# A change to a kernel

A Trainium2 kernel in Tile for eight cores. Each change is traced through the code before it is run; then its result is given, and at the end why.

## The inputs

From the reference program:

~~~python
D_MODEL = 1024
BATCH = 1
SEQ = 1024
DEPTH = 1
GRID_W = 64
CTX_LEN = 256
HEAD_DIM = 64
ATTN_HEADS = 8
ATTN_KV_HEADS = 2
GQA_GROUP = ATTN_HEADS // ATTN_KV_HEADS
RET_HEADS = 8
ATTN_WIDTH = ATTN_HEADS * HEAD_DIM
KV_WIDTH = ATTN_KV_HEADS * HEAD_DIM
RET_WIDTH = RET_HEADS * HEAD_DIM
MIX_WIDTH = ATTN_WIDTH + RET_WIDTH
IN_PROJ_WIDTH = ATTN_WIDTH + 2 * KV_WIDTH + 4 * RET_WIDTH
SPLITS = (ATTN_WIDTH, ATTN_WIDTH + KV_WIDTH, ATTN_WIDTH + 2 * KV_WIDTH,
          ATTN_WIDTH + 2 * KV_WIDTH + RET_WIDTH, ATTN_WIDTH + 2 * KV_WIDTH + 2 * RET_WIDTH,
          ATTN_WIDTH + 2 * KV_WIDTH + 3 * RET_WIDTH)
FFN_HIDDEN = -(-8 * D_MODEL // (3 * 256)) * 256
N_MOD = 6
QBLOCK = 128
RET_CHUNK = 128
ROPE_BASE = 10000.0
ATTN_SCALE = HEAD_DIM ** -0.5
EPS = 1e-6
kernel_name = 'hybrid_gqa_retention_dit_block'
_drawn_inputs = setup_float32
def setup_float32(seed: int = 0) -> dict:
    key = jax.random.key(0)
    ks = jax.random.split(key, 18)
    D = D_MODEL
    nrm = lambda k, shape: jax.random.normal(k, shape, jnp.float32)
    w = lambda k, shape, fan_in, g=1.0: nrm(k, shape) * (g * fan_in ** -0.5)
    gain = lambda k, shape: 1.0 + 0.05 * nrm(k, shape)
    gammas = 1.0 - 2.0 ** (-5.0 - jnp.arange(RET_HEADS, dtype=jnp.float32))
    base = jnp.log(-jnp.log(gammas))
    return {
        'x': nrm(ks[0], (BATCH, SEQ, D)),
        'c': nrm(ks[1], (BATCH, D)),
        'ctx': nrm(ks[2], (BATCH, CTX_LEN, D)),
        'c_ctx': nrm(ks[3], (D,)),
        'w_mod': w(ks[4], (DEPTH, D, N_MOD * D), D, 0.5),
        'b_mod': 0.02 * nrm(ks[5], (DEPTH, N_MOD * D)),
        'g_pre_mix': gain(ks[6], (DEPTH, D)),
        'g_post_mix': gain(ks[7], (DEPTH, D)),
        'g_pre_ffn': gain(ks[8], (DEPTH, D)),
        'g_post_ffn': gain(ks[9], (DEPTH, D)),
        'w_in': w(ks[10], (DEPTH, D, IN_PROJ_WIDTH), D),
        'q_norm_g': gain(ks[11], (DEPTH, HEAD_DIM)),
        'k_norm_g': gain(ks[12], (DEPTH, HEAD_DIM)),
        'ret_decay_fwd': base + 0.1 * nrm(ks[13], (DEPTH, RET_HEADS)),
        'ret_decay_bwd': base + 0.1 * nrm(ks[14], (DEPTH, RET_HEADS)),
        'w_out': w(ks[15], (DEPTH, MIX_WIDTH, D), MIX_WIDTH),
        'w_ffn_in': w(ks[16], (DEPTH, D, 2 * FFN_HIDDEN), D),
        'w_ffn_out': w(ks[17], (DEPTH, FFN_HIDDEN, D), FFN_HIDDEN),
    }
def setup_float32(seed=0):
    import zlib
    import numpy as np
    out = dict(_drawn_inputs(seed))
    spreads = {}
    factors = {'g_post_mix': 3.746,
     'g_pre_ffn': 2.991,
     'g_post_ffn': 3.8,
     'q_norm_g': 8.0,
     'k_norm_g': 8.0}
    for name, (base, spread) in spreads.items():
        noise = np.random.default_rng([zlib.crc32(name.encode()), seed]).standard_normal(out[name].shape)
        drawn = base * np.exp(spread * noise) if base else spread * noise
        out[name] = __import__('jax').numpy.asarray(drawn.astype(out[name].dtype))
    for name, factor in factors.items():
        out[name] = (out[name] * factor).astype(out[name].dtype)
    return out
def setup_inputs():
    return {k: jnp.asarray(v).astype(jnp.bfloat16) for k, v in setup_float32(0).items()}
~~~

## The kernel

This version passes the check below. Parts that the changes do not touch are left out, as marked.

~~~python
import numpy as np
import concourse.bass as bass
from concourse import mybir
from concourse.libnrt import PhysicalAddress, get_dma_mask_from_physical, logical_to_physical_core_id
BF = mybir.dt.bfloat16
H16 = mybir.dt.float16
F32 = mybir.dt.float32
ACT = mybir.ActivationFunctionType
OP = mybir.AluOpType
AX = mybir.AxisListType
ET = mybir.EngineType
EPS = 1e-6
D = 1024
HID = 2816
ALL = [list(range(8))]
DEPTH = 3
WBUFS = 18
def input_shard_spec():
    eight = ("core_a", "core_b", "hbm")
    return {
        "x": (None, eight, None),
        "c": (None, eight),
        "c_ctx": (eight,),
        "w_mod": (None, eight, None),
    }
# ... lines 26 to 38 left out
def kernel(tc, ins, outs):
    nc = tc.nc
    V, S, G, T = nc.vector, nc.scalar, nc.gpsimd, nc.tensor
# ... lines 42 to 50 left out
    ):
        n = [0]
        def sb(shape, dt, name, tag=None):
            return cp.tile(shape, dt, name=name, tag=tag or name)
        def tmp(shape, dt, tag, bufs=2):
            n[0] += 1
            return kp.tile(shape, dt, name=f"{tag}_{n[0]}", tag=tag, bufs=bufs)
        def psB(shape=(128, 512), dt=F32, hint="psB"):
            n[0] += 1
            return pp.tile(list(shape), dt, name=f"{hint}{n[0]}", tag="B", bufs=8)
        modr = sb([128, 8, 32], F32, "modr")
        modr2 = sb([128, 8, 32], F32, "modr2")
        KX = sb([128, 8, 256], H16, "KX")
        VX = sb([128, 8, 130], BF, "VX")
# ... lines 65 to 74 left out
        ):
            sems = list(cc.sems)
            def bcast(dst, src, repeat=None, rearrange=None):
                s = sems.pop(0)
                kw = dict(repeat=repeat) if repeat else dict(rearrange=rearrange)
                inc = cc.remote_dma_broadcast_einops(dst, src, remote_sem=s, **kw)
                cc.wait_inc(s, inc, acquire=[dst])
            issued = []
            def dep(d, on, why):
                tc.add_manual_dep(d.ins, on.ins.name, mybir.DependencyInfo(mybir.DependencyClass.Sync, mybir.DependencyReason.DATA), reason=why)
            def wload(dst, src, after=None):
                d = nc.sync.dma_start(out=dst, in_=src)
                if len(issued) >= DEPTH:
                    dep(d, issued[-DEPTH], "pace the weight stream")
                if after is not None:
                    dep(d, after, "behind an exchange")
                issued.append(d)
            def wtile():
                n[0] += 1
                return wp.tile([128, 2048], BF, name=f"w{n[0]}", tag="w")
            def wpiece(src, after=None):
                t = wtile()
                wload(t[:].rearrange("p (k n) -> p k n", k=src.shape[1]) if len(src.shape) == 3 else t[:], src, after)
                return t
            def wblock(src, c0, after=None):
                return [wpiece(src[:, 4 * h:4 * h + 4, c0:c0 + 512], after if h == 0 else None) for h in range(2)]
            wmod = ins["w_mod"][0]
            win = ins["w_in"][0].rearrange("(k p) n -> p k n", p=128)
            wo = ins["w_out"][0].rearrange("(k p) n -> p k n", p=128)
            crow = sb([1, 2, 128], BF, "crow")
# ... lines 105 to 112 left out
            S.dma_start(out=vecs[48:56, :], in_=ins["g_pre_mix"][0].rearrange("(r q) -> r q", q=128))
            wm1 = wpiece(wmod[:, 0:2048])
            xt = sb([128, D], BF, "xt")
            nc.sync.dma_start(out=xt[:], in_=ins["x"][0])
# ... lines 117 to 119 left out
            def load_kv(hf, after=None):
                wload(w_kv[0][:, 1024 * hf:1024 * hf + 1024].rearrange("p (k n) -> p k n", k=4), win[:, 4 * hf:4 * hf + 4, 512:768], after)
            load_kv(0)
            pid = nc.gpsimd.partition_id()
# ... lines 124 to 127 left out
            KC = sb([128, 2, 256], H16, "KC")
            QT = sb([128, 8, 128], H16, "QT")
            vpay = sb([128, 2, 65], BF, "vpay")
            VC = sb([128, 2, 2, 65], BF, "VC")
            one2 = float(np.array([1, 1], np.float16).view(np.float32)[0])
            def f32v(ap):
                return ap.rearrange("p a b -> p (a b)").bitcast(F32)
# ... lines 135 to 139 left out
            V.memset(VC[:, :, :, 64:65], 1.0)
            epst = sb([128, 1], F32, "epst")
            V.memset(epst[:], EPS)
            onet = sb([128, 1], F32, "onet")
            V.memset(onet[:], 1.0)
            ln8 = sb([128, 1], F32, "ln8")
            V.memset(ln8[:], float(np.log(0.125)))
            ident = tab[:, 0:128]
            identh = sb([128, 128], H16, "identh")
            def warm(ps, count):
                for _ in range(count):
                    T.matmul(ps[:, 0:512], ident, xt[:, 0:512], start=True, stop=True, skip_group_check=True)
            def rstd(ss, width, dt=F32):
                r = tmp([128, width], dt, f"rstd{width}{dt}", bufs=4)
                m = tmp([128, width], F32, f"ms{width}", bufs=4)
                S.activation(m[:], ss, ACT.Ln, bias=epst[:])
                S.activation(r[:], m[:], ACT.Exp, scale=-0.5)
                return r
            def sumsq(src, s):
                junk = tmp([128, D], BF, "junk", bufs=1)
                S.activation(junk[:, 0:src.shape[-1]], src, ACT.Square, scale=1.0 / 32, accum_out=s)
            ccol = psB([128, 2])
            for v in range(2):
                T.matmul(ccol[:, v:v + 1], crow[:, v, :], oneb[:], start=(v == 0), stop=True, skip_group_check=True)
            csil = sb([128, 2], BF, "csil")
            ce = sb([128, 2], F32, "ce")
            S.activation(ce[:], ccol[:], ACT.Exp, scale=-1.0)
            S.dma_start(out=dec[:, 0:8], in_=ins["ret_decay_fwd"][0].partition_broadcast(128))
            S.dma_start(out=dec[:, 8:16], in_=ins["ret_decay_bwd"][0].partition_broadcast(128))
            V.tensor_scalar(ce[:], ce[:], 1.0, None, OP.add)
            V.reciprocal(ce[:], ce[:])
            V.tensor_tensor(csil[:], ce[:], ccol[:], OP.mult)
            psm = psB([128, 16, 2])
            for b in range(16):
                gate = T.matmul(psm[:, b, :], wm1[:, b * 128:(b + 1) * 128], csil[:], start=(b == 0), stop=True, skip_group_check=True)
            def spin1(count):
                wsp = psB(hint="wm")
                for _ in range(count):
                    T.matmul(wsp[:], wm1[:, 0:128], wm1[:, 0:512], start=True, stop=True, skip_group_check=True)
            spin1(2)
            vT = sb([128, 80], F32, "vT")
            ptv = psB([128, 56], BF)
            T.transpose(ptv[:], vecs[:], tab[0:56, 0:56])
            spin1(3)
            mod1 = sb([128, 32], F32, "mod1")
            V.tensor_copy(mod1[:], psm[:].rearrange("p a b -> p (a b)"))
            bcast(modr[:], mod1[:], repeat="R p f -> S p R f")
            G.dma_start(out=dec[:, 16:17], in_=ins["ret_decay_fwd"][0, bass.ds(pid, 1)].partition_broadcast(128))
            G.dma_start(out=dec[:, 17:18], in_=ins["ret_decay_bwd"][0, bass.ds(pid, 1)].partition_broadcast(128))
            load_kv(1, gate)
            w_qa = [wpiece(win[:, 0:4, 0:512]), wtile()]
            for k in (4, 6):
                wload(w_qa[1][:, 512 * (k - 4):512 * (k - 2)].rearrange("p (k n) -> p k n", k=2), win[:, k:k + 2, 0:512])
            w_kr = [wpiece(win[:, 0:4, 1280:1792])]
            ct = sb([128, 2, D], BF, "ct", tag="s4a")
            wload(ct[:], ins["ctx"][0].rearrange("(t p) d -> p t d", p=128))
            for i, g in enumerate(("g_post_mix", "g_pre_ffn", "g_post_ffn")):
                nc.sync.dma_start(out=vecs2[8 * i:8 * i + 8, :], in_=ins[g][0].rearrange("(r q) -> r q", q=128))
            lns = sb([128, 1], F32, "lns")
            xsc = sb([128, 1], F32, "xsc")
            xsi = sb([128, 1], F32, "xsi")
            xts = sb([128, D], H16, "xts")
            def xhat(src):
                s = sb([128, 2], F32, "sx")
                sumsq(src[:, 0:512], s[:, 0:1])
                jx = tmp([128, 512], F32, "sl")
                V.tensor_tensor_reduce(jx[:], src[:, 512:1024], src[:, 512:1024], 1.0 / D, EPS, OP.mult, OP.add, s[:, 1:2])
                V.tensor_copy(identh[:], ident)
                S.activation(vT[:, 0:56], ptv[:], ACT.Copy)
                m = tmp([128, 1], F32, "ms1", bufs=4)
                r = tmp([128, 1], F32, "rstd1", bufs=4)
                S.activation(m[:], s[:, 0:1], ACT.Ln, bias=s[:, 1:2])
                S.activation(r[:], m[:], ACT.Exp, scale=-0.5)
                xh = tmp([128, D], H16, "xh", bufs=3)
                V.tensor_scalar(xh[:], src, r[:], None, OP.mult)
                G.tensor_scalar(lns[:], m[:], -0.5, 0.0, OP.mult, OP.min)
                return xh
            def transposes(xh):
                pt = psB([128, 8, 128], H16)
                for k in range(8):
                    T.transpose(pt[:, k, :], xh[:, k * 128:(k + 1) * 128], identh[:])
                return pt
            xh = xhat(xt[:])
            lg = sb([128, 18], F32, "lg")
            wk = sb([128, 8, 2], F32, "wk")
            wq = sb([128, 8, 2], F32, "wq")
            wc = sb([128, 2, 2], F32, "wc")
            gam = sb([128, 1], F32, "gam")
            A1 = sb([128, 8, 128], F32, "A1", tag="s4b")
            A2 = sb([128, 8, 128], F32, "A2", tag="s4c")
            posc = sb([128, 8], F32, "posc")
            ropeb = sb([128, 2, 128], BF, "ropeb")
            b3 = lambda ap, m: ap.unsqueeze(m).to_broadcast([128, 8, 128])
            G.tensor_copy(posc[:], tab[:, 384:392])
            G.tensor_copy(ropeb[:, 0, :], ropet[:])
            G.tensor_scalar(ropeb[:, 1, :], ropet[:], 0.125, None, OP.mult)
            S.activation(lg[:, 0:16], dec[:, 0:16], ACT.Exp)
            G.tensor_tensor(A1[:], b3(tab[:, 128:256], 1), b3(lg[:, 0:8], 2), OP.mult)
            G.tensor_tensor(A2[:], b3(tab[:, 256:384], 1), b3(lg[:, 8:16], 2), OP.mult)
            ptx = [psB([128, 5, 128], H16) for _ in range(2)]
            for k in range(8):
                T.transpose(ptx[k // 5][:, k % 5, :], xh[:, k * 128:(k + 1) * 128], identh[:])
            m1 = sb([128, 2, 8, 2], F32, "m1")
            V.tensor_reduce(m1[:].rearrange("p a k v -> p (a k v)"), modr[:].rearrange("p r f -> p f r"), AX.X, OP.add)
            V.tensor_tensor(m1[:].rearrange("p a k v -> p (a k) v"), m1[:].rearrange("p a k v -> p (a k) v"),
                            vT[:, 0:16].unsqueeze(2).to_broadcast([128, 16, 2]), OP.add)
            Am = sb([128, 8, 2], F32, "Am")
            V.scalar_tensor_tensor(Am[:], m1[:, 1], 1.0, vT[:, 48:56].unsqueeze(2).to_broadcast([128, 8, 2]), OP.add, OP.mult)
            hT = sb([128, 8, 128], H16, "hT", tag="s2b")
            for k in range(8):
                if k < 5:
                    V.tensor_scalar(hT[:, k, :], ptx[0][:, k, :], Am[:, k, 0:1], m1[:, 0, k, 0:1], OP.mult, OP.add)
                else:
                    S.activation(hT[:, k, :], ptx[1][:, k - 5, :], ACT.Identity, scale=Am[:, k, 0:1], bias=m1[:, 0, k, 0:1])
            for d in range(2):
                S.activation(wk[:, :, d], lg[:, 8 * d:8 * d + 8], ACT.Exp, scale=posc[:, d:d + 1])
                S.activation(wq[:, :, d], lg[:, 8 * d:8 * d + 8], ACT.Exp, scale=posc[:, 6 + d:7 + d])
            Cq, Sq, Ck, Sk = (sb([128, 64], H16, f"rt{i}") for i in range(4))
            def rope_tab(Ct, St, o):
                V.tensor_tensor(Ct[:], ropet[:, 0:64], gqk[:, o:o + 64], OP.mult)
                V.tensor_tensor(St[:, 0:32], ropet[:, 64:96], gqk[:, o + 32:o + 64], OP.mult)
                V.tensor_tensor(St[:, 32:64], ropet[:, 96:128], gqk[:, o:o + 32], OP.mult)
            crs = []
            csum = {}
            def ctx_sq(t):
                csum[t] = tmp([128, 1], F32, "ss", bufs=4)
                sumsq(ct[:, t, :], csum[t][:])
            def ctx_rstd(t):
                crs.append(rstd(csum[t][:], 1))
            def ctx_hat(t):
                xh = tmp([128, D], H16, "xh", bufs=3)
                V.tensor_scalar(xh[:], ct[:, t, :], crs[t][:], None, OP.mult)
                ch.append(xh)
# ... lines 273 to 278 left out
            def proj(w, ncol, lhs=None, ks=range(8)):
                ps = psB([128, 512], hint="proj")
                for k in ks:
                    if len(w) == 2:
                        r = w[k // 4][:, (k % 4) * 512:(k % 4) * 512 + 512]
                    else:
                        r = w[0][:, k * 256:(k + 1) * 256]
                    T.matmul(ps[:, 0:ncol], hT[:, k, :] if lhs is None else lhs(k), r, start=(k == ks[0]), stop=(k == ks[-1]))
                return ps
            def heads(ap):
                return ap.rearrange("p (h e) -> p h e", e=64)
            def squares(ps, H):
                sq = tmp([128, H, 64], F32, f"sq{H}", bufs=1 if H > 2 else 3)
                S.activation(sq[:], ps, ACT.Square, scale=0.125)
                return sq
            def head_ss(sq, H):
                ss = tmp([128, H], F32, f"ssh{H}", bufs=4)
                V.tensor_reduce(ss[:], sq[:], AX.X, OP.add)
                return ss
            def rope(dst, src, Ct, St, H, dt, tag, E=V, mid=None):
                t1 = tmp([128, H, 64], dt, f"{tag}1", bufs=1)
                t2 = tmp([128, H, 64], dt, f"{tag}2", bufs=1)
                E.tensor_tensor(t1[:], src, Ct.unsqueeze(1).to_broadcast([128, H, 64]), OP.mult)
                if mid:
                    mid()
                for h in range(2):
                    E.tensor_tensor(t2[:, :, 32 * h:32 * h + 32], src[:, :, 32 - 32 * h:64 - 32 * h],
                                    St[:, 32 * h:32 * h + 32].unsqueeze(1).to_broadcast([128, H, 32]), OP.mult)
                E.tensor_tensor(dst, t1[:], t2[:], OP.add)
            def spin(count):
                warm(psB(hint="wm"), count)
# ... lines 310 to 312 left out
            kraw = tmp([128, 2, 64], H16, "kraw")
            S.activation(kraw[:], heads(pk[:, 0:128]), ACT.Copy)
            ss = head_ss(sq, 2)
            r = rstd(ss[:], 2)
# ... lines 317 to 322 left out
            def q_mm(ks):
                for k in ks:
                    T.matmul(pq[:], hT[:, k, :], w_qa[k // 4][:, (k % 4) * 512:(k % 4) * 512 + 512], start=(k == 0), stop=(k == 7))
# ... lines 326 to 330 left out
            qraw = tmp([128, 8, 64], H16, "qraw", bufs=1)
            g_q = S.activation(qraw[:], heads(pq[:]), ACT.Copy)
            kpay = sb([64, 256], H16, "kpay")
            V.tensor_copy(kpay[:], kps[:].rearrange("p a b -> p (a b)"))
            bcast(KX[0:64], kpay[:], repeat="R p f -> S p R f")
            bcast(VX[:], vpay[:].rearrange("p a b -> p (a b)"), repeat="R p f -> S p R f")
            w_kr.append(wpiece(win[:, 4:8, 1280:1792], g_q))
            w_vr = wblock(win, 1792)
            w_qr = wblock(win, 768)
            w_gr = wblock(win, 2304)
            wm2 = [wpiece(wmod[:, 2048 * (1 + i):2048 * (2 + i)]) for i in range(2)]
            gates = {}
            w_o = [wblock(wo, 0)]
# ... lines 344 to 354 left out
            S.activation(xsc[:], lns[:], ACT.Exp)
            S.activation(xsi[:], lns[:], ACT.Exp, scale=-1.0)
            S.activation(lg[:, 16:18], dec[:, 16:18], ACT.Exp)
            for d in range(2):
                S.activation(gam[64 * d:64 * d + 64, :], lg[64 * d:64 * d + 64, 16 + d:17 + d], ACT.Exp, scale=-128.0)
            for d in range(2):
                for t in range(2):
                    S.activation(wc[:, d, t:t + 1], lg[:, 16 + d:17 + d], ACT.Exp, scale=posc[:, 2 + 2 * d + t:3 + 2 * d + t], bias=ln8[:])
            gz = sb([128, 64, 8], F32, "gz")
            G.memset(gz[:, :, 0:1], 0.0)
            G.tensor_copy(gz[:, :, 1:8], gam[:].unsqueeze(2).to_broadcast([128, 64, 7]))
            G.tensor_scalar(xts[:], xt[:], xsc[:], None, OP.mult)
            qrope = tmp([128, 8, 64], H16, "qrope", bufs=1)
            rope(qrope[:], qraw[:], Cq[:], Sq[:], 8, H16, "rq")
            qn = tmp([128, 8, 64], H16, "qn", bufs=1)
            V.tensor_tensor(qn[:], qrope[:], rq[:].unsqueeze(2).to_broadcast([128, 8, 64]), OP.mult)
            hcp = [None, None]
            def ctx_T(t):
                for k in range(8):
                    if t == 0 and k % 4 == 0:
                        hcp[k // 4] = psB([128, 4, 2, 128], H16)
                    T.transpose(hcp[k // 4][:, k % 4, t, :], ch[t][:, k * 128:(k + 1) * 128], identh[:])
            ctx_hat(0)
            def context_h():
                for k in (0, 4, 1, 5, 2, 6, 3, 7):
                    src = hcp[k // 4][:, k % 4].rearrange("p t q -> p (t q)")
                    if k >= 4:
                        S.activation(hcT[:, k, :], src, ACT.Identity, scale=Am[:, k, 1:2], bias=m1[:, 0, k, 1:2])
                    else:
                        V.tensor_scalar(hcT[:, k, :], src, Am[:, k, 1:2], m1[:, 0, k, 1:2], OP.mult, OP.add)
            mask = sb([128, 8, 128], BF, "mask")
            krr = sb([128, 8, 64], BF, "krr")
            kd = sb([128, 8, 2, 64], BF, "kd", tag="s2c")
            vr = sb([128, 8, 64], BF, "vr")
            krw = tmp([128, 8, 64], BF, "krw", bufs=1)
            def ret_k(pkr):
                S.activation(krw[:], heads(pkr[:]), ACT.Copy)
                rope(krr[:], krw[:], ropeb[:, 1, 0:64], ropeb[:, 1, 64:128], 8, BF, "rr", E=G)
                for d in range(2):
                    G.tensor_tensor(kd[:, :, d, :], krr[:], wk[:, :, d:d + 1].to_broadcast([128, 8, 64]), OP.mult)
            vrw = tmp([128, 8, 64], BF, "vrw", bufs=1)
            vsum = tmp([128, 8], F32, "vsum", bufs=1)
            def steps(w, done):
                box = []
                def step(k):
                    if k == 0:
                        box.append(psB(hint="proj"))
                    T.matmul(box[0][:], hT[:, k, :], w[k // 4][:, (k % 4) * 512:(k % 4) * 512 + 512], start=(k == 0), stop=(k == 7))
                    if k == 7:
                        done(box[0])
                return [lambda k=k: step(k) for k in range(8)]
            spin(3)
            pid_pe = nc.tensor.partition_id()
            spin(3)
            sk = steps(w_kr, ret_k)
            for f in sk[0:4]:
                f()
            for hf in range(2):
                pt = psB([64, 4, 128], H16)
                for h in range(4):
                    T.transpose(pt[:, h, :], qn[:, 4 * hf + h, :], identh[:])
                V.tensor_copy(QT[0:64, 4 * hf:4 * hf + 4], pt[:])
            E1 = tmp([128, 8, 128], BF, "xh", bufs=3)
            def mask_sum():
                V.tensor_tensor(mask[:], E1[:], ident.unsqueeze(1).to_broadcast([128, 8, 128]), OP.add)
            def ret_v(pvr):
                S.activation(vrw[:], heads(pvr[:]), ACT.Copy)
            def ret_vc():
                V.tensor_reduce(vsum[:], vrw[:], AX.X, OP.add)
                V.tensor_scalar(vsum[:], vsum[:], 1.0 / 64, None, OP.mult)
                G.tensor_tensor(vr[:], vrw[:], vsum[:].unsqueeze(2).to_broadcast([128, 8, 64]), OP.subtract)
            KXv = KX[:].rearrange("p r (v t) -> p r v t", v=2)
            mx3 = sb([128, 8, 3], F32, "mx3")
            mxn = sb([128, 8], H16, "mxn")
            def score_x(h, bs=(0, 1)):
                for b in bs:
                    ps = psB(hint="S")
                    T.matmul(ps[:], QT[:, h, :], KXv[:, 4 * b:4 * b + 4, h // 4, :], start=True, stop=True)
                    V.tensor_reduce(mx3[:, h, b:b + 1], ps[:], AX.X, OP.max)
            def score_c(h2):
                ps = psB([128, 2, 256], hint="SC")
                for u in range(2):
                    h = 2 * h2 + u
                    T.matmul(ps[:, u, :], QT[:, h, :], KC[:, h // 4, :], start=(u == 0), stop=True, skip_group_check=True)
                V.tensor_reduce(mx3[:, 2 * h2:2 * h2 + 2, 2], ps[:], AX.X, OP.max)
            def row_max(kv):
                hs = slice(4 * kv, 4 * kv + 4)
                mm = tmp([128, 4], F32, "mm")
                V.tensor_reduce(mm[:], mx3[:, hs, :], AX.X, OP.max)
                V.tensor_scalar(mxn[:, hs], mm[:], -1.0, None, OP.mult)
            def max_row(kv):
                hs = slice(4 * kv, 4 * kv + 4)
                pm = psB([128, 4, 128], hint="pm")
                for u in range(4):
                    T.matmul(pm[64:65, u, :], mxn[:, 4 * kv + u:4 * kv + u + 1], identh[:], start=(u == 0), stop=True, skip_group_check=True)
                gates["mr"] = S.activation(QT[64:65, hs, :], pm[64:65], ACT.Copy)
            mixT = sb([128, 8, 128], BF, "mixT")
            att = sb([128, 8, 64], BF, "att")
            def attend(kv, lag, fill):
                hs = slice(4 * kv, 4 * kv + 4)
                po = psB([128, 4, 65], hint="po")
                pts = {}
                for kt in range(10 + lag):
                    if kt < 10:
                        ps = psB([128, 512], hint="ST")
                        kl = KC[:, kv, kt * 128:(kt + 1) * 128] if kt < 2 else KXv[:, kt - 2, kv, :]
                        T.matmul(ps[:], kl, QT[:, hs, :], start=True, stop=True)
                        PT = tmp([128, 4, 128], BF, "PT", bufs=7)
                        S.activation(PT[:], ps[:].rearrange("p (h q) -> p h q", h=4), ACT.Exp)
                        pts[kt] = PT
                    for f in fill.get(kt, ()):
                        f()
                    if kt >= lag:
                        j = kt - lag
                        vv = VC[:, j, kv, :] if j < 2 else VX[:, j - 2, 65 * kv:65 * kv + 65]
                        for u in range(4):
                            T.matmul(po[:, u, :], pts[j][:, u, :], vv, start=(j == 0 and u == 0), stop=(j == 9), skip_group_check=True)
                return po
            def att_norm(kv, po):
                hs = slice(4 * kv, 4 * kv + 4)
                rs = tmp([128, 4, 1], F32, "rs")
                V.reciprocal(rs[:], po[:, :, 64:65])
                V.tensor_tensor(att[:, hs, :], po[:, :, 0:64], rs[:].to_broadcast([128, 4, 64]), OP.mult)
            def att_T(kv):
                pt = psB([128, 2, 128], BF)
                for j in range(2):
                    T.transpose(pt[:, j, :], att[:, 4 * kv + 2 * j:4 * kv + 2 * j + 2, :].rearrange("p a b -> p (a b)"), ident)
                S.activation(mixT[:, 2 * kv:2 * kv + 2, :], pt[:], ACT.Copy)
            knc = []
            def ctx_kv(t):
                pc = proj(w_kv, 256, lambda k, t=t: hcT[:, k, t * 128:(t + 1) * 128])
                cps[t] = (pc, squares(heads(pc[:, 0:128]), 2))
            cps = {}
            css = sb([128, 2, 2], F32, "css")
            kc1 = sb([128, 2, 2, 64], H16, "kc1")
            knc = sb([128, 4, 64], H16, "knc")
            def ctx_ss(t):
                V.tensor_reduce(css[:, t, :], cps[t][1][:], AX.X, OP.add)
            def ctx_kn():
                r = rstd(css[:].rearrange("p t h -> p (t h)"), 4)
                for t in range(2):
                    V.tensor_tensor(kc1[:, t], heads(cps[t][0][:, 0:128]), r[:, 2 * t:2 * t + 2].unsqueeze(2).to_broadcast([128, 2, 64]), OP.mult)
                V.tensor_tensor(knc[:], kc1[:].rearrange("p t h e -> p (t h) e"), gkh[:].unsqueeze(1).to_broadcast([128, 4, 64]), OP.mult)
            def ctx_v(t):
                S.activation(VC[:, t, :, 0:64], heads(cps[t][0][:, 128:256]), ACT.Copy)
            def ctx_kT():
                pt = psB([64, 2, 2, 128], H16)
                for t in range(2):
                    for h in range(2):
                        T.transpose(pt[:, h, t, :], knc[:, 2 * t + h, :], identh[:])
                S.activation(KC[0:64], pt[:].rearrange("p h t q -> p h (t q)"), ACT.Copy)
            kdc = sb([128, 2, 2, 64], BF, "kdc")
            vrc = sb([128, 2, 64], BF, "vrc")
            vcs = sb([128, 2], F32, "vcs")
            stf = sb([128, 64, 8], F32, "stf", tag="s2e")
            stb = sb([128, 8, 64], BF, "stb")
            def own_proj(t, between={}):
                po = psB([128, 128])
                for k in range(8):
                    if k in between:
                        between[k]()
                    for i, w in enumerate((w_kr, w_vr)):
                        T.matmul(po[:, 64 * i:64 * i + 64], hcT[:, k, t * 128:(t + 1) * 128], w[k // 4][:, bass.ds(pid_pe * 64 + (k % 4) * 512, 64)],
                                 start=(k == 0 and i == 0), stop=(k == 7), skip_group_check=True)
                for d in range(2):
                    S.activation(kdc[:, t, d, :], po[:, 0:64], ACT.Copy, scale=wc[:, d, t:t + 1])
                ops_[t] = po
            ops_ = {}
            def own_v(t):
                po = ops_[t]
                V.tensor_reduce(vcs[:, t:t + 1], po[:, 64:128], AX.X, OP.add)
                V.tensor_scalar(vcs[:, t:t + 1], vcs[:, t:t + 1], 1.0 / 64, None, OP.mult)
                V.tensor_scalar(vrc[:, t, :], po[:, 64:128], vcs[:, t:t + 1], None, OP.subtract)
            def own_state():
                st0 = psB([128, 64])
                for t in range(2):
                    T.matmul(st0[:], kdc[:, t].rearrange("p a b -> p (a b)"), vrc[:, t, :], start=(t == 0), stop=(t == 1))
                S.activation(KVs[:, :, 0], st0[:], ACT.Copy)
            def send_kv():
                pkv = psB([128, 8, 64])
                for h in range(8):
                    T.matmul(pkv[:, h, :], kd[:, h].rearrange("p a b -> p (a b)"), vr[:, h, :], start=(h == 0), stop=True, skip_group_check=True)
                kvs = sb([128, 8, 64], BF, "kvs")
                gates["kv"] = S.activation(kvs[:], pkv[:], ACT.Copy)
                bcast(KVr[:], kvs[:], rearrange="R p S f -> S p R f")
            KVs = sb([128, 64, 8], F32, "KVs")
            def load_wo():
                w_o[1].append(wpiece(wo[:, 4:8, 512:1024], gates["kv"]))
            def order_kv():
                G.tensor_copy(KVs[64:128, :, 1:8], KVr[64:128, ::-1, :][:, 0:7, :].rearrange("p c e -> p e c"))
            def order_kv0():
                S.activation(KVs[0:64, :, 1:8], KVr[0:64, 0:7, :].rearrange("p c e -> p e c"), ACT.Copy)
            def scan():
                f = lambda t: t[:].rearrange("p e c -> p (e c)")
                V.tensor_tensor_scan(f(stf), f(gz), f(KVs), 0.0, OP.mult, OP.add)
            def scan_send():
                gates["st"] = S.activation(stb[0:64], stf[0:64].rearrange("p e c -> p c e"), ACT.Copy)
                G.tensor_copy(stb[64:128], stf[64:128].rearrange("p e c -> p c e")[:, ::-1, :])
                bcast(STr[:], stb[:], rearrange="R p S f -> S p R f")
            qrr = sb([128, 8, 64], BF, "qrr")
            qq = sb([128, 8, 2, 64], BF, "qq", tag="s2c")
            kT = sb([128, 4, 128], BF, "kTr")
            qT = sb([128, 4, 128], BF, "qTr")
            qdT = sb([128, 8, 128], BF, "qdT")
            inn = sb([128, 2, 4, 128], BF, "inn")
            mod2 = sb([128, 32], F32, "mod2")
            gs = sb([128, 512], F32, "gs")
            def ret_q(pqr):
                qrw = tmp([128, 8, 64], BF, "krw", bufs=1)
                S.activation(qrw[:], heads(pqr[:]), ACT.Copy)
                rope(qrr[:], qrw[:], ropeb[:, 0, 0:64], ropeb[:, 0, 64:128], 8, BF, "rr", E=G, mid=order_kv)
            def ret_qq():
                for d, E in ((0, V), (1, G)):
                    E.tensor_tensor(qq[:, :, d, :], qrr[:], wq[:, :, d:d + 1].to_broadcast([128, 8, 64]), OP.mult)
            def mod_2():
                psm = psB([128, 32])
                for b in range(32):
                    T.matmul(psm[:, b:b + 1], wm2[b // 16][:, (b % 16) * 128:(b % 16) * 128 + 128], csil[:, 0:1], start=(b == 0), stop=True, skip_group_check=True)
                S.activation(mod2[:], psm[:], ACT.Copy)
                bcast(modr2[:], mod2[:], repeat="R p f -> S p R f")
            th = tmp([128, 512], F32, "sl")
            gp = []
            def gate_p(pg):
                gp.append(pg)
                V.tensor_scalar(th[:], pg[:], -80.0, None, OP.max)
            gate_s = [lambda: S.activation(th[:], th[:], ACT.Exp, scale=-1.0),
                      lambda: S.activation(th[:], th[:], ACT.Ln, bias=onet[:]),
                      lambda: S.activation(th[:], th[:], ACT.Exp, scale=-1.0)]
            def gate_m():
                V.tensor_tensor(gs[:], th[:], gp[0][:], OP.mult)
            def ret_kT():
                pt = psB([128, 4, 128], BF)
                for j in range(4):
                    T.transpose(pt[:, j, :], krr[:, 2 * j:2 * j + 2, :].rearrange("p a b -> p (a b)"), ident)
                S.activation(kT[:], pt[:], ACT.Copy)
            def ret_qT():
                pt = psB([128, 4, 128], BF)
                for j in range(4):
                    T.transpose(pt[:, j, :], qrr[:, 2 * j:2 * j + 2, :].rearrange("p a b -> p (a b)"), ident)
                V.tensor_copy(qT[:], pt[:])
            def ret_qdT():
                pt = psB([128, 8, 128], BF)
                for h in range(8):
                    T.transpose(pt[:, h, :], qq[:, h].rearrange("p a b -> p (a b)"), ident)
                V.tensor_copy(qdT[:], pt[:])
            def inner(par):
                pi = psB([128, 4, 128])
                rows = slice(64 * par, 64 * par + 64)
                for j in range(4):
                    T.matmul(pi[:, j, :], kT[rows, j, :], qT[rows, j, :], start=(j == 0), stop=True, skip_group_check=True)
                V.tensor_tensor(inn[:, par], pi[:], mask[:].rearrange("p (j t) q -> p t j q", t=2)[:, par], OP.mult)
            m2 = sb([128, 32], F32, "m2")
            gmf = sb([128, 2, 8], BF, "gmf")
            Af = sb([128, 8], F32, "Af")
            def vecs2_T():
                ptv2 = psB([128, 24], BF)
                T.transpose(ptv2[:], vecs2[:], tab[0:24, 0:24])
                S.activation(vT[:, 56:80], ptv2[:], ACT.Copy)
            def mod_2sum():
                V.tensor_reduce(m2[:], modr2[:].rearrange("p r f -> p f r"), AX.X, OP.add)
                V.tensor_tensor(m2[:], m2[:], vT[:, 16:48], OP.add)
                V.tensor_tensor(gmf[:, 0, :], m2[:, 0:8], vT[:, 56:64], OP.mult)
                V.tensor_tensor(gmf[:, 1, :], m2[:, 24:32], vT[:, 72:80], OP.mult)
                V.scalar_tensor_tensor(Af[:], m2[:, 16:24], 1.0, vT[:, 64:72], OP.add, OP.mult)
            def grow_mm(g):
                r = []
                for b in range(2):
                    ps = psB(hint="gr")
                    r.append(ps)
                    for k in range(4):
                        T.matmul(ps[:, 128 * k:128 * k + 128], gmf[:, g, 4 * b + k:4 * b + k + 1].to_broadcast([128, 128]), ident, start=(k == 0), stop=True, skip_group_check=True)
                return r
            def grow_ev(g, r, bs=(0, 1)):
                if len(Grow) == g:
                    Grow.append(sb([128, D], BF, f"Grow{g}"))
                for b in bs:
                    V.tensor_copy(Grow[g][:, 512 * b:512 * b + 512], r[b][:])
            def grow(g):
                grow_ev(g, grow_mm(g))
            Grow = []
            prs = {}
            def ret_out():
                pr = psB([128, 8, 64])
                prs[0] = pr
                for h in range(8):
                    T.matmul(pr[:, h, :], inn[:, h % 2, h // 2, :], vr[:, h, :], start=(h == 0), stop=False, skip_group_check=True)
                for h in range(8):
                    T.matmul(pr[:, h, :], qdT[:, h, :], STr[:, h, :], start=False, stop=True, skip_group_check=True)
                prs[1] = squares(pr[:], 8)
            def run(*fs):
                for f in fs:
                    f()
            def sx(h, b):
                return lambda: score_x(h, (b,))
            ctx_T(0)
            ctx_hat(1)
            run(sx(0, 0))
            ctx_T(1)
            run(sx(0, 1))
            context_h()
            S.activation(E1[:], A1[:], ACT.Exp, scale=-1.0)
            run(sx(1, 0))
            run(sx(1, 1), sx(2, 0), *sk[4:8])
            ctx_kv(0)
            ctx_ss(0)
            run(sx(2, 1))
            ctx_kv(1)
            ctx_ss(1)
            sv = steps(w_vr, ret_v)
            run(sx(3, 0))
            ctx_kn()
            run(*sv[0:4])
            run(sx(3, 1))
            run(*sv[4:6])
            ctx_v(0)
            ctx_v(1)
            ctx_kT()
            run(*sv[6:8])
            score_c(0)
            score_c(1)
            row_max(0)
            sq_ = steps(w_qr, ret_q)
            own_proj(0, {2: sq_[0], 5: sq_[1]})
            max_row(0)
            w_o.append([wpiece(wo[:, 0:4, 512:1024], gates["mr"])])
            own_proj(1)
            ret_vc()
            mask_sum()
            sg = steps(w_gr, gate_p)
            ln = lambda *f: list(f)
            po0 = attend(0, 5, {
                0: ln(lambda: own_v(0), sx(4, 0), *sq_[2:4]),
                1: ln(lambda: own_v(1), sx(4, 1), *sq_[4:6]),
                2: ln(send_kv, load_wo, sx(5, 0), *sq_[6:8]),
                3: ln(sx(5, 1), own_state, sx(6, 0)),
                4: ln(ret_kT, sx(6, 1), order_kv0),
                5: ln(sx(7, 0), sx(7, 1)),
                6: ln(scan, lambda: score_c(2), sg[0]),
                7: ln(scan_send, lambda: score_c(3), lambda: row_max(1), *sg[1:3]),
                8: ln(ret_qq, vecs2_T, *sg[3:6]),
                9: ln(ret_qT, *sg[6:8]),
                10: ln(lambda: max_row(1), gate_s[0]),
                11: ln(gate_s[1], mod_2),
                12: ln(gate_s[2], lambda: inner(0)),
                13: ln(lambda: inner(1)),
            })
            att_norm(0, po0)
            pm = []
            first_mm = [(0, 0), (0, 0), (0, 0)]
            cols = [(0, 512), (512, 896), (896, 1024)]
            def out_mm(half, g, ks):
                a, e = cols[g]
                if len(pm) == g:
                    pm.append(psB([128, e - a], hint="op"))
                o = a % 512
                for k4 in ks:
                    T.matmul(pm[g][:], mixT[:, 4 * half + k4, :], w_o[a // 512][half][:, 512 * k4 + o:512 * k4 + o + e - a],
                             start=(first_mm[g] == (half, k4)), stop=(half == 0 and k4 == 3))
            prg = sb([128, 8, 64], F32, "prg", tag="s2e")
            retb = sb([128, 512], BF, "retb")
            rss = []
            def ret_ss():
                rss.append(head_ss(prs[1], 8))
            def ret_norm():
                r = rstd(rss[0][:], 8)
                V.tensor_tensor(prg[:], prs[0][:], heads(gs[:]), OP.mult)
                V.tensor_tensor(heads(retb[:]), prg[:], r[:].unsqueeze(2).to_broadcast([128, 8, 64]), OP.mult)
            def ret_T():
                pt = psB([128, 4, 128], BF)
                for j in range(4):
                    T.transpose(pt[:, j, :], retb[:, 128 * j:128 * j + 128], ident)
                S.activation(mixT[:, 4:8, :], pt[:], ACT.Copy)
            po1 = attend(1, 3, {
                0: ln(ret_qdT),
                1: ln(gate_m),
                2: ln(lambda: att_T(0)),
                3: ln(ret_out),
                4: ln(ret_ss),
                5: ln(ret_norm, lambda: out_mm(0, 0, (0, 1))),
                6: ln(lambda: out_mm(0, 1, (0, 1))),
                8: ln(mod_2sum),
                9: ln(ret_T),
            })
            att_norm(1, po1)
            xn = sb([128, D], F32, "xn", tag="s4a")
            nres = sb([128, D], F32, "nres", tag="s4b")
            def rstd_row(srcs, after_first=None, scaled=None):
                p = tmp([128, 3], F32, "trip")
                e = tmp([128, 1], F32, "tripe")
                for i, src in enumerate(srcs):
                    sumsq(src, p[:, i:i + 1])
                    if i == 0 and after_first:
                        after_first()
# ... lines 748 to 751 left out
                if scaled:
                    S.activation(scaled[0][:], m[:], ACT.Exp, scale=-0.5, bias=lns[:])
                S.activation(r[:], m[:], ACT.Exp, scale=-0.5)
                return r
            hv = [slice(*c) for c in cols]
# ... lines 757 to 766 left out
            rsc = sb([128, 1], F32, "rsc")
            r = rstd_row([p[:] for p in pm], lambda: V.tensor_tensor(nres[:, hv[0]], pm[0][:], Grow[0][:, hv[0]], OP.mult), [rsc])
            for b in range(1, 3):
                V.tensor_tensor(nres[:, hv[b]], pm[b][:], Grow[0][:, hv[b]], OP.mult)
# ... lines 771 to 775 left out
            nr = tmp([128, 256], F32, "nr", bufs=1)
            S.activation(nr[:], nres[:, 768:1024], ACT.Copy, scale=rsc[:])
            G.tensor_tensor(xh[:, 768:1024], nr[:], xts[:, 768:1024], OP.add)
            parts = [(0, 2, S), (2, 5, V), (5, 6, V), (6, 8, S)]
# ... lines 780 to 786 left out
            def first_tile(ks):
                for k in ks:
                    for t in range(4):
                        T.matmul(pa0[t // 2][:, t % 2, :], wab0[0][k // 4][:, (k % 4) * 512 + t * 128:(k % 4) * 512 + t * 128 + 128], hfT[:, k, 0:129],
                                 start=(t % 2 == 0 and k == 0), stop=(k == 5), skip_group_check=True)
            for k0, k1, E in parts:
# ... lines 793 to 797 left out
                for k in range(k0, k1):
                    if E is V:
                        V.tensor_scalar(hfT[:, k, 0:128], pt[:, k - k0, :], Af[:, k:k + 1], None, OP.mult)
                    else:
                        S.activation(hfT[:, k, 0:128], pt[:, k - k0, :], ACT.Copy, scale=Af[:, k:k + 1])
            for b in range(3):
                V.scalar_tensor_tensor(xn[:, hv[b]], nres[:, hv[b]], r[:], xt[:, hv[b]], OP.mult, OP.add)
            r2 = rstd_row([xn[:, h] for h in hv], lambda: grow_ev(1, g1, (0,)))
            grow_ev(1, g1, (1,))
            S.preload_act_table(ACT.Silu)
# ... lines 808 to 812 left out
            R = sb([128, 128], F32, "R")
            def rho_rows():
                ps = psB([128, 128])
                for i in range(2):
                    T.matmul(ps[:], rhl[:, i:i + 1].to_broadcast([128, 128]), identh[:], start=(i == 0), stop=(i == 1))
                V.tensor_copy(R[:], ps[:])
            hid = sb([128, 22, 128], BF, "hid")
            for j in range(6):
                nt = 4 if j < 5 else 2
                wab = wab0 if j == 0 else []
                for o in (0, HID) if j else ():
                    c0 = o + 512 * j
                    wab.append(wblock(wi, c0, gates["st"] if j == 1 and not o else None) if nt == 4 else [wpiece(wi[:, :, c0:c0 + 256])])
                pab = [pa0 if j == 0 and ab == 0 else [psB([128, 2, 129]) for _ in range(nt // 2)] for ab in range(2)]
                for ab in range(2):
# ... lines 828 to 851 left out
            def out2(g, k, w2):
                a, e = cols[g]
                T.matmul(py[g][:], hid[:, k, :], w2[:, 1024 * (k % 2) + a:1024 * (k % 2) + e], start=(k == 0), stop=(k == 21))
            for j in range(11):
                w2 = wpiece(wf[:, 2 * j:2 * j + 2, :])
                if j >= 9:
                    last.append(w2)
# ... lines 859 to 862 left out
            for g in range(3):
                for k in range(18, 22):
                    out2(g, k, last[k // 2 - 9])
            r = rstd_row([p[:] for p in py], lambda: V.tensor_tensor(nres[:, hv[0]], py[0][:], Grow[1][:, hv[0]], OP.mult))
            yo = sb([128, D], BF, "yo", tag="s2b")
            for b in range(1, 3):
# ... lines 869 to 889 left out
~~~

## The check

Each version is built for the chip and then run in the instruction-level simulator with its race detector on. The run must end, and the outputs must be finite and agree with the reference within bounds. A version can fail by a data race, a semaphore race, a deadlock, NaN or inf, wrong values, a read of memory that it has not written, or a refusal by the build. The simulator fills memory that was never written with NaN and refuses most reads of bytes that still belong to an earlier tile. Tile gives a tile its slot at its first write; tiles of one tag take their slots in the order in which the code first writes them, while other ready work may be reordered; a deadlock over slots is found when the kernel is built. The race detector takes semaphore waits and drains, with what follows from them, as order. Queue order serves between TensorE's matmuls and transposes, except in the row-tile case below; on another engine it does not order a compute instruction's write after an earlier compute instruction's read, whatever the distance. It also counts as data races, when nothing orders them, two engines on one PSUM bank and 32-partition quadrant, reads included; two matmuls from different row tiles of one tiling mode into one bank and quadrant; and two Pool instructions in which different Q7 cores both read or both write the same 16 partitions, the cores being counted from each operand's start partition. A wait on an engine's compute instruction covers its earlier compute instructions. Most reads of SBUF or PSUM bytes last written under another tensor's name are refused, padding included.

## Change 1, to the kernel above

~~~diff
--- before.py
+++ after.py
@@ -190,9 +190,9 @@
             w_qa = [wpiece(win[:, 0:4, 0:512]), wtile()]
             for k in (4, 6):
                 wload(w_qa[1][:, 512 * (k - 4):512 * (k - 2)].rearrange("p (k n) -> p k n", k=2), win[:, k:k + 2, 0:512])
-            w_kr = [wpiece(win[:, 0:4, 1280:1792])]
             ct = sb([128, 2, D], BF, "ct", tag="s4a")
             wload(ct[:], ins["ctx"][0].rearrange("(t p) d -> p t d", p=128))
+            w_kr = [wpiece(win[:, 0:4, 1280:1792])]
             for i, g in enumerate(("g_post_mix", "g_pre_ffn", "g_post_ffn")):
                 nc.sync.dma_start(out=vecs2[8 * i:8 * i + 8, :], in_=ins[g][0].rearrange("(r q) -> r q", q=128))
             lns = sb([128, 1], F32, "lns")
@@ -407,7 +407,7 @@
             pid_pe = nc.tensor.partition_id()
             spin(3)
             sk = steps(w_kr, ret_k)
-            for f in sk[0:4]:
+            for f in sk[0:3]:
                 f()
             for hf in range(2):
                 pt = psB([64, 4, 128], H16)
@@ -516,9 +516,10 @@
                     for i, w in enumerate((w_kr, w_vr)):
                         T.matmul(po[:, 64 * i:64 * i + 64], hcT[:, k, t * 128:(t + 1) * 128], w[k // 4][:, bass.ds(pid_pe * 64 + (k % 4) * 512, 64)],
                                  start=(k == 0 and i == 0), stop=(k == 7), skip_group_check=True)
+                ops_[t] = po
+            def own_k(t):
                 for d in range(2):
-                    S.activation(kdc[:, t, d, :], po[:, 0:64], ACT.Copy, scale=wc[:, d, t:t + 1])
-                ops_[t] = po
+                    S.activation(kdc[:, t, d, :], ops_[t][:, 0:64], ACT.Copy, scale=wc[:, d, t:t + 1])
             ops_ = {}
             def own_v(t):
                 po = ops_[t]
@@ -648,7 +649,7 @@
                 return lambda: score_x(h, (b,))
             ctx_T(0)
             ctx_hat(1)
-            run(sx(0, 0))
+            run(sx(0, 0), sk[3])
             ctx_T(1)
             run(sx(0, 1))
             context_h()
@@ -675,23 +676,26 @@
             row_max(0)
             sq_ = steps(w_qr, ret_q)
             own_proj(0, {2: sq_[0], 5: sq_[1]})
+            own_proj(1, {3: sq_[2]})
             max_row(0)
             w_o.append([wpiece(wo[:, 0:4, 512:1024], gates["mr"])])
-            own_proj(1)
+            run(sq_[3])
+            own_k(0)
+            own_k(1)
             ret_vc()
             mask_sum()
             sg = steps(w_gr, gate_p)
             ln = lambda *f: list(f)
             po0 = attend(0, 5, {
-                0: ln(lambda: own_v(0), sx(4, 0), *sq_[2:4]),
-                1: ln(lambda: own_v(1), sx(4, 1), *sq_[4:6]),
-                2: ln(send_kv, load_wo, sx(5, 0), *sq_[6:8]),
+                0: ln(lambda: own_v(0), sx(4, 0), *sq_[4:6]),
+                1: ln(lambda: own_v(1), sx(4, 1), *sq_[6:8]),
+                2: ln(send_kv, load_wo, sx(5, 0), sg[0]),
                 3: ln(sx(5, 1), own_state, sx(6, 0)),
                 4: ln(ret_kT, sx(6, 1), order_kv0),
                 5: ln(sx(7, 0), sx(7, 1)),
-                6: ln(scan, lambda: score_c(2), sg[0]),
-                7: ln(scan_send, lambda: score_c(3), lambda: row_max(1), *sg[1:3]),
-                8: ln(ret_qq, vecs2_T, *sg[3:6]),
+                6: ln(scan, lambda: score_c(2), sg[1]),
+                7: ln(scan_send, lambda: score_c(3), lambda: row_max(1), *sg[2:4]),
+                8: ln(ret_qq, vecs2_T, *sg[4:6]),
                 9: ln(ret_qT, *sg[6:8]),
                 10: ln(lambda: max_row(1), gate_s[0]),
                 11: ln(gate_s[1], mod_2),
~~~

### Trace

1. Hunks, in order.
 - Weight loads: `wload(ct[:], ...)` now precedes the first `w_kr` piece. Touches the sync queue, tags `s4a` and `w`, and the pacing list `issued`.
 - `sk[0:4]` becomes `sk[0:3]`, and `sk[3]` runs after `sx(0, 0)`. Touches one "proj" PSUM tile (tag `B`).
 - `own_proj` loses its two ScalarE evacuations to the new `own_k(t)`, through `ops_`. Touches `kdc`, `wc` and the `po` banks.
 - `own_proj(1, {3: sq_[2]})` moves ahead of `max_row(0)`, with `sq_[3]`, `own_k(0)` and `own_k(1)` after it.
 - In attention 0's fill table, `sq_[4:6]` goes to kt 0, `sq_[6:8]` to kt 1, `sg[0]` to kt 2, and of the remaining `sg` steps 1 and 3 move one kt earlier.

2. Load order. Does the swap disturb a slot or form a cycle? `ct` has tag `s4a` and takes no `w` slot, so the `w` tiles keep their order: wm1, `w_kv[0]`, two `w_qa`, `w_kr[0]`. With `DEPTH = 3`, the `ct` load follows the load three entries back (`w_qa[0]`), and `w_kr[0]` follows the one three back from it (the k=4 half of `w_qa[1]`). Both are earlier entries with no dependence on the moved ones, so no cycle arises.

3. `sk[3]` moved. Steps 0, 1, 2 still run before the Q transposes, 3 runs after `score_x(0, (0,))`, and 4 to 7 later. `start=(k == 0)` and `stop=(k == 7)` still mark the ends. The intervening matmuls write other tiles, and live PSUM tiles do not share a bank, so their `first_mm` cannot clear this group's bits. The accumulation is intact.

4. `own_k`. `ops_[t] = po` is still set at the end of `own_proj`, and both projections precede `own_k(0)`. `kdc[:, t, d, :]` is written for t = 0, 1 and d = 0, 1 before `own_state` at kt 3. `wc` is written long before. ScalarE reads `po[:, 0:64]` and VectorE reads `po[:, 64:128]` of one bank; both go through the same tile, and Tile serializes same-bank accesses of two engines within a tensor. This place is sound.

5. PSUM slots, eight under tag `B`. First writes now run: ops 0, the Q "proj", ops 1, `pm`, ST0, S(4,0), ST1, S(4,1), ST2, `pkv`, S(5,0), the gate "proj", and so on. After `max_row` the held tiles are ops 0, ops 1 and the Q projection, which leaves five. From kt 2 the long-lived ones are the gate tile and, from kt 5, `po0`; ops 0 and 1 are released by `own_v` at kt 0 and 1 and by `own_k`. Does holding the gate tile from kt 2 until `gate_m` exhaust the slots? Two held of eight leaves six for tiles that a reduce or a copy releases. No cycle over slots appears.

6. `max_row(0)` later. `QT[64:65, hs, :]` is still written before attention 0's first `T.matmul(ps[:], kl, QT[:, hs, :], ...)`. `gates["mr"]` is set before the `wpiece` that uses it, and `w_vr`, `w_qr`, `w_gr` were queued earlier, so nothing that `mr` needs sits behind that load.

7. Gate steps: kt 2 runs 0, kt 6 runs 1, kt 7 runs 2 and 3, kt 8 runs 4 and 5, kt 9 runs 6 and 7. Every k occurs once, in order, and `gate_p` fires at kt 9, before `gate_s[0]` at kt 10.

8. Q steps: 0 and 1 in `own_proj(0)`, 2 in `own_proj(1)`, 3 next, 4 and 5 at kt 0, 6 and 7 at kt 1. Step 7 calls `done(box[0])`, which is `ret_q`, so `ret_q` moves from kt 2 to kt 1. What else does it carry?
 - It calls `rope(qrr[:], qrw[:], ..., E=G, mid=order_kv)`.
 - `rope` runs `if mid: mid()` after its first multiply.
 - `order_kv` is `G.tensor_copy(KVs[64:128, :, 1:8], KVr[64:128, ::-1, :][:, 0:7, :]...)`.
 So `KVr` is read at kt 1.

9. Who writes `KVr`? In the printed code only `bcast(KVr[:], kvs[:], rearrange="R p S f -> S p R f")`, inside `send_kv`, with `cc.wait_inc(s, inc, acquire=[dst])` making later readers wait for the exchange.
 - Before: kt 2 was `ln(send_kv, load_wo, sx(5, 0), *sq_[6:8])`, so `send_kv` was traced first and `order_kv` last in that list.
 - After: kt 1 is `ln(lambda: own_v(1), sx(4, 1), *sq_[6:8])`, then kt 2 is `ln(send_kv, ...)`.
 The trip at kt = 1 traces the read of `KVr`, and the trip at kt = 2 traces its writer.

10. Could Tile still put the read behind the exchange? Tile derives read-after-write, write-after-read and write-after-write from the access history in trace order. At kt 1 the history of `KVr` has no exchange, so `order_kv` acquires no wait on it. The later broadcast becomes a write after that read. Reordering of ready work respects these edges and cannot restore the data flow. `order_kv0` at kt 4 remains correct, but it covers only partitions 0 to 63.

11. What does the Pool copy obtain? Elements c = 0..6 of partitions 64 to 127, reversed, come from bytes that no exchange has filled. `KVr` is created in omitted lines (probably 65 to 74); whether anything initializes it there is not visible. No printed line does. Without an initial write the read hits memory never written, or a tile with no slot yet. With some initial zero fill the result would instead be a finite but wrong backward state: `scan` reads `KVs`, `scan_send` ships `stb[64:128]`, and `ret_out` uses `STr`.

12. Could a race be reported first? The broadcasts from peers land in `KVr` after a local read. If the exchange tells senders that the destination is free, that read is ordered before them; the helper's internals are not printed. A data race is therefore possible, while the read before the write is certain on every schedule.

13. Remaining places, briefly. `qrw` reuses tag `krw` (bufs 1) after `krw`'s readers in `ret_k`, traced far earlier. `qq` shares `s2c` with `kd`, but `ret_qq` at kt 8 still follows `send_kv`'s reads at kt 2. `KVs` columns 1 to 7 are still written before `scan` at kt 6, only with bad contents in the upper half.

14. Weighing: the certain fault is `order_kv`, carried by `ret_q` to kt 1, ahead of `send_kv` at kt 2. The likeliest report is a read of unwritten `KVr`. NaN downstream, wrong values and a race with the incoming broadcast are the lesser alternatives. The forecast is a failure by reading memory never written.

Verdict before the run: it reads memory that it has not written, or goes out of bounds (chance of passing: 4 in 100).

### Result

The version read memory that it had not written, or went out of bounds.

~~~text
concourse.bass_interp.WorkerFailure: Worker process crashed during simulation: 1 (exit code 1), 2 (exit code 1), 3 (exit code 1), 4 (exit code 1), 5 (exit code 1), 6 (exit code 1), 7 (exit code 1), 8 (exit code 1)
Worker 1 raised RuntimeError: Attempt to read data for sbuf tensor KVr_110 (id: 10) accessed memory that's uninitialized
(The other workers' errors are in this exception's `raised`, and on stderr.)
~~~

## Trying a fix

Steps 8 and 9 found it: `KVr_110` in the message is the tile `KVr`, read by `order_kv` inside `ret_q` when `sq_[7]` runs at kt 1, while `send_kv` traces its broadcast only at kt 2. All eight workers crash; only worker 1's error is printed. The last Q step must follow `send_kv`.

~~~diff
--- before.py
+++ after.py
@@ -689,6 +689,6 @@
             po0 = attend(0, 5, {
                 0: ln(lambda: own_v(0), sx(4, 0), *sq_[4:6]),
-                1: ln(lambda: own_v(1), sx(4, 1), *sq_[6:8]),
-                2: ln(send_kv, load_wo, sx(5, 0), sg[0]),
+                1: ln(lambda: own_v(1), sx(4, 1), sq_[6]),
+                2: ln(send_kv, load_wo, sx(5, 0), sq_[7], sg[0]),
                 3: ln(sx(5, 1), own_state, sx(6, 0)),
                 4: ln(ret_kT, sx(6, 1), order_kv0),
~~~

`send_kv` now precedes `sq_[7]`, so `order_kv` waits for the exchange named in `acquire=[dst]`, and the Pool order around `rope` is that of the passing kernel. The Q steps still run 0 to 7 once each. The Q projection keeps its PSUM slot until kt 2, as before the change, and is evacuated before the gate tile's first matmul in trace order. Eight slots should suffice; a second fault hidden by the crash is the remaining risk. Chance of passing: 90 in 100.

The patched version passed the check.

The run confirms that the read of `KVr` now follows its exchange; the patched version was not run on a chip. The patch cures the fault. It gives up one part of the change: `sq_[7]`, and with it `ret_q`, returns to kt 2. "The last Q step must follow `send_kv`" is too strong: only `order_kv` must, and taking it out of `rope` would be another place to mend, untested.

## Why change 1 failed

Tile derives dependencies in the order in which the code issues accesses, and `cc.wait_inc(s, inc, acquire=[dst])` holds this core's later accesses of the buffer, not its earlier ones. Before the change, kt 2 listed `send_kv` ahead of `*sq_[6:8]`; that order alone gave `order_kv` its wait for the peers' pushes. `sq_[6]` may stay at kt 1, as only k = 7 calls `done`.

A chip would be harmed (not run): with no wait, the copy takes whatever bytes `KVr` holds and the backward state in `scan` is built from them.

The trace in hindsight. The forecast was right, by the real cause; steps 8 to 10 decided it. The result settles step 11's doubt: no initial fill in the left-out lines covers all the bytes that were read.

Step 2 holds: the three entries before `ct` are now `w_qa[0]`, the k=4 load and the k=6 load, so `issued[-3]` is `w_qa[0]`. Step 11 is wrong at "Elements c = 0..6" if c counts the slots of `KVr`: `KVr[64:128, ::-1, :][:, 0:7, :]` reverses before it slices, so the copy reads slots 7 down to 1. The forecast does not turn on that.

Step 11's guess at where `KVr` is created rested on left-out lines, as did step 12's remark on the exchange's internals. Step 12's "certain on every schedule" leans on the same internals: the code shows only that the read has no wait for the peers' pushes, not that none of them can land before it. Step 5's slot count is a sketch rather than a full tally; the patched version, which keeps nearly the same order, was built and ran without a deadlock.

To carry over. When steps of an interleaved schedule move to an earlier slot, expand the callback that the last step fires, and check that every buffer it reads is filled by a call, such as an exchange, that is issued before it.
